# A change to a kernel

A Trainium2 kernel in Tile for eight cores. Each change is traced through the code before it is run; then its result is given, and at the end why.

## The inputs

From the reference program:

~~~python
D_MODEL = 1024
BATCH = 1
SEQ = 1024
DEPTH = 1
RET_HEADS = 4
RET_HEAD_DIM = 128
RET_WIDTH = RET_HEADS * RET_HEAD_DIM
RET_CHUNK = 128
SWA_Q_HEADS = 8
SWA_KV_HEADS = 2
SWA_HEAD_DIM = 64
SWA_WIDTH = SWA_Q_HEADS * SWA_HEAD_DIM
SWA_KV_WIDTH = SWA_KV_HEADS * SWA_HEAD_DIM
WINDOW = 128
MIX_WIDTH = RET_WIDTH + SWA_WIDTH
IN_COLS = 4 * RET_WIDTH + SWA_WIDTH + 2 * SWA_KV_WIDTH
ROPE_THETA = 10000.0
PEER_HEADS = 8
PEER_N_KEYS = 128
PEER_N_EXPERTS = PEER_N_KEYS * PEER_N_KEYS
PEER_QUERY_DIM = 256
PEER_HALF = PEER_QUERY_DIM // 2
PEER_TOPK = 16
PEER_TOKEN_BLOCK = 128
LN_EPS = 1e-5
GN_EPS = 1e-6
ALPHA = (2.0 * DEPTH) ** 0.25
BETA = (8.0 * DEPTH) ** -0.25
NEG_INF = -1e30
kernel_name = "hymba_retnet_swa_peer_deepnorm"
_drawn_inputs = setup_float32
def setup_float32(seed: int = 0) -> dict:
    key = jax.random.key(0)
    ks = jax.random.split(key, 13)
    f32 = jnp.float32
    col_scale = jnp.concatenate([
        jnp.ones((2 * RET_WIDTH,), f32),
        jnp.full((RET_WIDTH,), BETA, f32),
        jnp.ones((RET_WIDTH,), f32),
        jnp.ones((SWA_WIDTH + SWA_KV_WIDTH,), f32),
        jnp.full((SWA_KV_WIDTH,), BETA, f32),
    ])
    x = jax.random.normal(ks[0], (BATCH, SEQ, D_MODEL), f32)
    w_in = jax.random.normal(ks[1], (DEPTH, D_MODEL, IN_COLS), f32) * (D_MODEL ** -0.5) * col_scale
    ret_gn_w = 1.0 + 0.02 * jax.random.normal(ks[2], (DEPTH, RET_WIDTH), f32)
    swa_sinks = 0.5 * jax.random.normal(ks[3], (DEPTH, SWA_Q_HEADS), f32)
    w_out = jax.random.normal(ks[4], (DEPTH, MIX_WIDTH, D_MODEL), f32) * (MIX_WIDTH ** -0.5) * BETA
    ln1_w = 1.0 + 0.02 * jax.random.normal(ks[5], (DEPTH, D_MODEL), f32)
    ln1_b = 0.02 * jax.random.normal(ks[6], (DEPTH, D_MODEL), f32)
    w_pq = jax.random.normal(ks[7], (DEPTH, D_MODEL, PEER_HEADS * PEER_QUERY_DIM), f32) * (D_MODEL ** -0.5)
    peer_sub_keys = jax.random.normal(ks[8], (DEPTH, PEER_HEADS, 2, PEER_N_KEYS, PEER_HALF), f32) * (PEER_HALF ** -0.5)
    peer_u = jax.random.normal(ks[9], (DEPTH, PEER_N_EXPERTS, D_MODEL), f32) * (D_MODEL ** -0.5) * BETA
    peer_v = jax.random.normal(ks[10], (DEPTH, PEER_N_EXPERTS, D_MODEL), f32) * BETA
    ln2_w = 1.0 + 0.02 * jax.random.normal(ks[11], (DEPTH, D_MODEL), f32)
    ln2_b = 0.02 * jax.random.normal(ks[12], (DEPTH, D_MODEL), f32)
    return {"x": x, "w_in": w_in, "ret_gn_w": ret_gn_w, "swa_sinks": swa_sinks, "w_out": w_out,
            "ln1_w": ln1_w, "ln1_b": ln1_b, "w_pq": w_pq, "peer_sub_keys": peer_sub_keys,
            "peer_u": peer_u, "peer_v": peer_v, "ln2_w": ln2_w, "ln2_b": ln2_b}
def setup_float32(seed=0):
    import zlib
    import numpy as np
    out = dict(_drawn_inputs(seed))
    spreads = {}
    factors = {'ret_gn_w': 5.7, 'swa_sinks': 8.0, 'ln2_w': 2.829, 'ln2_b': 2.887}
    for name, (base, spread) in spreads.items():
        noise = np.random.default_rng([zlib.crc32(name.encode()), seed]).standard_normal(out[name].shape)
        drawn = base * np.exp(spread * noise) if base else spread * noise
        out[name] = __import__('jax').numpy.asarray(drawn.astype(out[name].dtype))
    for name, factor in factors.items():
        out[name] = (out[name] * factor).astype(out[name].dtype)
    return out
def setup_inputs():
    return {k: jnp.asarray(v).astype(jnp.bfloat16) for k, v in setup_float32(0).items()}
~~~

## The kernel

This version passes the check below.

~~~python
import numpy as np
import ml_dtypes
import concourse.bass as bass
import concourse.tile as tile
from concourse import mybir
from concourse.kernels.custom_comms.mesh import (
    tile_mesh_allgather_device,
    tile_mesh_alltoall_device,
    tile_mesh_reducescatter_device,
)
F32 = mybir.dt.float32
BF = mybir.dt.bfloat16
U32 = mybir.dt.uint32
ALU = mybir.AluOpType
ACT = mybir.ActivationFunctionType
AX = mybir.AxisListType
GROUPS = [list(range(8))]
P = 128
ALPHA = 2.0 ** 0.25
LN_EPS = 1e-5
GN_EPS = 1e-6
CORES = ("core_a", "core_b", "hbm")
PAIR_ROWS = [16 // (a + 1) for a in range(16)]
PAIR_START = [sum(PAIR_ROWS[:a]) for a in range(16)]
NPAIR = sum(PAIR_ROWS)
NS = 32
ND = P - NS
def input_shard_spec():
    return {
        "peer_v": (None, CORES, None),
    }
def _tables():
    log_g = np.log(1.0 - 2.0 ** (-5.0 - np.arange(4, dtype=np.float64)))
    t = np.arange(P, dtype=np.float64)
    def rope(pos, d):
        inv = 1.0 / (10000.0 ** (np.arange(0, d, 2, dtype=np.float64) / d))
        ang = pos[:, None] * inv[None, :]
        c, s = np.cos(ang), np.sin(ang)
        return np.concatenate([c, c], 1), np.concatenate([-s, s], 1)
    tabs, masks = [], []
    for c in range(8):
        pos = c * P + t
        cr, sr = rope(pos, 128)
        cs, ss = rope(pos, 64)
        cp, sp = rope(pos - P, 64)
        sc = 64 ** -0.5
        vs = np.exp(-(t[:, None] + 1) * log_g[None, :]) * 128 ** -0.5
        send = np.broadcast_to(np.exp(-c * P * log_g)[None, :], (P, 4))
        recv = np.broadcast_to(np.exp(c * P * log_g)[None, :], (P, 4))
        mj = np.broadcast_to((np.arange(8) < c).astype(np.float64)[None, :], (P, 8))
        eps = GN_EPS * np.exp(-2 * (t[:, None] + 1) * log_g[None, :])
        tabs.append(np.concatenate([cr, sr, cs, ss, cs * sc, ss * sc, cp, sp, vs, send, recv, mj, eps], 1))
        rel = (t[:, None] + P) - np.arange(2 * P)[None, :]
        ok = (rel >= 0) & (rel < P)
        if c == 0:
            ok = ok & (np.arange(2 * P)[None, :] >= P)
        masks.append(np.where(ok, 0.0, -1e30))
    f32 = np.stack(tabs).astype(np.float32)
    mask = np.stack(masks).astype(ml_dtypes.bfloat16)
    iota = np.broadcast_to(np.arange(P)[None, :], (P, P))
    start = np.repeat(np.broadcast_to(np.array(PAIR_START)[None, :], (P, 16)), 2, axis=1)
    dstart = np.repeat(np.broadcast_to(np.diff(np.array(PAIR_START), prepend=0)[None, :], (P, 16)), 2, axis=1)
    iota2 = np.repeat(iota, 2, axis=1)
    sel = np.zeros((P, P))
    sel[np.arange(P) % 8, np.arange(P)] = 1.0
    cst = np.concatenate([np.eye(P), np.triu(np.ones((P, P))), iota2, start, dstart, sel], 1).astype(ml_dtypes.bfloat16)
    avg = (np.arange(P)[:, None] // 8 == np.arange(P)[None, :] // 8) / 8.0
    return f32, mask, cst, avg.astype(np.float32)
def bc(ap, axis, n):
    shape = list(ap.shape)
    shape.insert(axis, n)
    return ap.unsqueeze(axis).to_broadcast(shape)
def kernel(tc, ins, outs):
    nc = tc.nc
    x, w_in, w_out, w_pq = ins["x"][0], ins["w_in"][0], ins["w_out"][0], ins["w_pq"][0]
    keys, pu, pv = ins["peer_sub_keys"][0], ins["peer_u"][0], ins["peer_v"][0]
    out = outs[0][0]
    f32_np, mask_np, cst_np, avg_np = _tables()
    NT = f32_np.shape[2]
    t_f32 = nc.inline_tensor(f32_np, "t_f32")
    t_mask = nc.inline_tensor(mask_np, "t_mask")
    t_cst = nc.inline_tensor(cst_np, "t_cst")
    t_avg = nc.inline_tensor(avg_np, "t_avg")
    V, S, G, T = nc.vector, nc.scalar, nc.gpsimd, nc.tensor
    import contextlib
    with contextlib.ExitStack() as es:
        cp = es.enter_context(tc.sbuf_pool(name="cp", bufs=1))
        big = es.enter_context(tc.sbuf_pool(name="big", bufs=1))
        es1 = es.enter_context(contextlib.ExitStack())
        wk = es1.enter_context(tc.sbuf_pool(name="p1", bufs=1))
        p1 = wk
        ps = es.enter_context(tc.psum_pool(name="ps", bufs=1))
        def psum(tag, shape, dt=F32, bufs=2):
            return ps.tile(shape, dt, name=tag, tag=tag, bufs=bufs)
        pid = nc.sync.partition_id()
        prev = nc.sync.snap(nc.s_max(pid - 1, 0)) if hasattr(nc, "s_max") else None
        early = big.tile([P, 8192], BF, name="early", tag="hA")
        wgrp = {}
        for nm, lo, hi in (("rk", 512, 1024), ("rv", 1024, 1536), ("sq", 2048, 2560), ("rq", 0, 512), ("rg", 1536, 2048),
                           ("skv", 2560, 2816)):
            wgrp[nm] = (p1.tile([P, 8, hi - lo], BF, name="w_" + nm, tag="w_" + nm), lo, hi)
        wv = w_in.rearrange("(k p) c -> p k c", p=P)
        def load_win(nm):
            t, lo, hi = wgrp[nm]
            for k in range(0, 8, 4 if nm == "skv" else 2):
                kk = k + (4 if nm == "skv" else 2)
                nc.sync.dma_start(out=t[:, k:kk, :], in_=wv[:, k:kk, lo:hi])
        xo = p1.tile([P, 1024], BF, name="xo")
        nc.sync.dma_start(out=xo[:], in_=x[bass.ds(pid * P, P), :])
        cst = cp.tile([P, cst_np.shape[1]], BF, name="cst")
        nc.sync.dma_start(out=cst[:], in_=t_cst[:, :])
        ident, triu, iota2 = cst[:, 0:128], cst[:, 128:256], cst[:, 256:512].rearrange("p (i u) -> p i u", u=2)
        startT, dstartT, sel = cst[:, 512:544], cst[:, 544:576], cst[0:8, 576:704]
        iota16 = cst[:, 256:288]
        load_win("rk")
        tab = p1.tile([P, NT], F32, name="tab")
        nc.sync.dma_start(out=tab[:], in_=t_f32[bass.ds(pid, 1), :, :].rearrange("o p n -> p (o n)"))
        o = 0
        def tk(n):
            nonlocal o
            o += n
            return tab[:, o - n:o]
        cr, sr, cs, ss, csq, ssq, cpv, spv = tk(128), tk(128), tk(64), tk(64), tk(64), tk(64), tk(64), tk(64)
        vs, send, recv, mj, epsr = tk(4), tk(4), tk(4), tk(8), tk(4)
        load_win("rv")
        xp = p1.tile([P, 1024], BF, name="xp", tag="xp")
        nc.sync.dma_start(out=xp[:], in_=x[bass.ds(((pid + 7) % 8) * P, P), :])
        load_win("skv")
        maskb = p1.tile([P, 256], BF, name="maskb")
        nc.sync.dma_start(out=maskb[:], in_=t_mask[bass.ds(pid, 1), :, :].rearrange("o p n -> p (o n)"))
        sink = cp.tile([P, 8], BF, name="sink")
        nc.sync.dma_start(out=sink[:], in_=ins["swa_sinks"][0:1, :].to_broadcast([P, 8]))
        load_win("sq")
        load_win("rq")
        gnw = p1.tile([P, 512], BF, name="gnw")
        nc.sync.dma_start(out=gnw[:], in_=ins["ret_gn_w"][0:1, :].to_broadcast([P, 512]))
        load_win("rg")
        wout = p1.tile([P, 8, 1024], BF, name="wout")
        wov = w_out.rearrange("(k p) c -> p k c", p=P)
        for k in (4, 5, 6, 7, 0, 1, 2, 3):
            nc.sync.dma_start(out=wout[:, k, :], in_=wov[:, k, :])
        lnc = cp.tile([8, 4, 128], BF, name="lnc")
        for i, nm in enumerate(("ln1_w", "ln1_b", "ln2_w", "ln2_b")):
            nc.sync.dma_start(out=lnc[:, i, :], in_=ins[nm][0].rearrange("(k p) -> k p", p=P))
        UT = big.tile([P, 16, 8, 128], BF, name="UT", tag="UT")
        ust = []
        for i, nm in enumerate(("rk", "rv", "sq", "rq")):
            ust.append(p1.tile([P, 4, 1024], BF, name=f"ust{i}", tag="w_" + nm))
            for j in range(4):
                nc.sync.dma_start(out=ust[i][:, j, :], in_=pu[bass.ds(pid * 2048 + (4 * i + j) * P, P), :])
        keyn = p1.tile([P, 16, 128], BF, name="keyn", tag="w_skv")
        nc.sync.dma_start(out=keyn[:], in_=keys.rearrange("h q k d -> (h q k) d").rearrange("(p r) d -> p r d", p=P))
        avg = cp.tile([P, P], F32, name="avg")
        nc.sync.dma_start(out=avg[:], in_=t_avg[:, :])
        wpq = big.tile([P, 8, 2048], BF, name="wpq", tag="R3")
        wpv = w_pq.rearrange("(k p) c -> p k c", p=P)
        wpd = []
        for i in range(4):
            for k in range(0, 8, 2):
                wpd.append(nc.sync.dma_start(out=wpq[:, k:k + 2, 512 * i:512 * (i + 1)],
                                             in_=wpv[:, k:k + 2, 512 * i:512 * (i + 1)]))
        halfn = cp.tile([P, 16], F32, name="halfn")
        G.memset(halfn[:], -0.5)
        es_m = es1.enter_context(contextlib.ExitStack())
        ET = mybir.EngineType
        es_m.enter_context(tc.manual_schedule(engines={ET.PE, ET.DVE, ET.Activation}))
        def transpose8(dst, src_ap, eng, n=8):
            tp = psum("tp", [P, n, 128], BF)
            for k in range(n):
                T.transpose(tp[:, k, :], src_ap[:, k * 128:(k + 1) * 128], ident)
            if eng is S:
                S.copy(dst, tp[:])
            else:
                V.tensor_copy(dst, tp[:])
        def ut(i, eng):
            transpose8(UT[:, i, :, :], ust[i // 4][:, i % 4, :], eng)
        xT = p1.tile([P, 8, 128], BF, name="xT")
        transpose8(xT[:], xo[:], V)
        mI = p1.tile([P, 7, 128], BF, name="mI")
        for j in range(7):
            V.tensor_scalar(mI[:, j, :], ident, mj[:, j:j + 1], None, op0=ALU.mult)
        def proj(nm, src):
            t, lo, hi = wgrp[nm]
            pj = psum("pj", [P, 512], F32, bufs=3)
            for k in range(8):
                T.matmul(pj[:, 0:hi - lo], src[:, k, :], t[:, k, :], start=(k == 0), stop=(k == 7))
            return pj
        def rope(dst, src, H, D, ct, st, add=None):
            s4 = src.rearrange("p (h d) -> p h d", h=H)
            hd = D // 2
            t1 = wk.tile([P, H, D], F32, name="rp1", tag="rp1", bufs=2)
            t2 = wk.tile([P, H, D], F32, name="rp2", tag="rp2", bufs=2)
            V.tensor_tensor(t1[:], s4, bc(ct, 1, H), op=ALU.mult)
            V.tensor_tensor(t2[:, :, 0:hd], s4[:, :, hd:D], bc(st[:, 0:hd], 1, H), op=ALU.mult)
            V.tensor_tensor(t2[:, :, hd:D], s4[:, :, 0:hd], bc(st[:, hd:D], 1, H), op=ALU.mult)
            (add or G).tensor_tensor(dst.rearrange("p (h d) -> p h d", h=H), t1[:], t2[:], op=ALU.add)
        rk = p1.tile([P, 512], BF, name="rk")
        pj = proj("rk", xT)
        rope(rk[:], pj[:], 4, 128, cr, sr)
        vn = p1.tile([P, 4, 128], BF, name="vn")
        pj = proj("rv", xT)
        V.tensor_tensor(vn[:], pj[:].rearrange("p (h d) -> p h d", h=4), bc(vs, 2, 128), op=ALU.mult)
        kvp = psum("mm", [P, 512], bufs=3)
        for h in range(4):
            T.matmul(kvp[:, h * 128:(h + 1) * 128], rk[:, h * 128:(h + 1) * 128], vn[:, h, :], start=True, stop=True)
        kvm = p1.tile([P, 512], BF, name="kvm")
        V.tensor_tensor(kvm[:].rearrange("p (h d) -> p h d", h=4), kvp[:].rearrange("p (h d) -> p h d", h=4),
                        bc(send, 2, 128), op=ALU.mult)
        kva = early[:, 0:4096].rearrange("p (a b) -> p a b", a=8)
        tile_mesh_allgather_device(tc, kva, kvm[:], "R p f -> S p R f", replica_groups=GROUPS)
        qkT = p1.tile([P, 8, 128], BF, name="qkT")
        tp = psum("tp", [P, 8, 128], BF)
        for h in range(4):
            T.transpose(tp[:, h, :], rk[:, h * 128:(h + 1) * 128], ident)
        S.copy(qkT[:, 4:8, :], tp[:, 0:4, :])
        xpT = p1.tile([P, 8, 128], BF, name="xpT")
        transpose8(xpT[:], xp[:], S)
        sk = p1.tile([P, 2, 128], BF, name="sk")
        sv = p1.tile([P, 2, 128], BF, name="sv")
        for i, (src, ct, st) in enumerate(((xpT, cpv, spv), (xT, cs, ss))):
            pj = proj("skv", src)
            rope(sk[:, i, :], pj[:, 0:128], 2, 64, ct, st)
            S.copy(sv[:, i, :], pj[:, 128:256])
        sq = p1.tile([P, 512], BF, name="sq")
        pj = proj("sq", xT)
        rope(sq[:], pj[:], 8, 64, csq, ssq, V)
        skT = p1.tile([64, 2, 256], BF, name="skT")
        tp = psum("tp", [64, 8, 128], BF)
        for kvh in range(2):
            for i in range(2):
                T.transpose(tp[:, 2 * kvh + i, :], sk[:, i, kvh * 64:(kvh + 1) * 64], ident)
        S.copy(skT[:].rearrange("p k (i t) -> p (k i) t", i=2), tp[:, 0:4, :])
        mx = cp.tile([P, 8], F32, name="mx")
        nmx = cp.tile([P, 8], F32, name="nmx")
        sm = cp.tile([P, 8], F32, name="sm")
        pT = early[:, 6144:8192].rearrange("p (a b c) -> p a b c", a=8, b=2)
        pbs = {}
        def scores(hh):
            sp = psum("mm", [P, 2, 256], bufs=3)
            for j in range(2):
                h = 2 * hh + j
                T.matmul(sp[:, j, :], sqT[:, h, :], skT[:, h // 4, :], start=True, stop=False)
                T.matmul(sp[:, j, :], ident, maskb[:], start=False, stop=True)
            c = slice(2 * hh, 2 * hh + 2)
            V.tensor_reduce(mx[:, c], sp[:], axis=AX.X, op=ALU.max)
            V.tensor_tensor(mx[:, c], mx[:, c], sink[:, c], op=ALU.max)
            V.tensor_scalar(nmx[:, c], mx[:, c], -1.0, None, op0=ALU.mult)
            pb = wk.tile([P, 2, 256], BF, name="pb", tag="pb", bufs=4)
            for j in range(2):
                h = 2 * hh + j
                S.activation(pb[:, j, :], sp[:, j, :], ACT.Exp, bias=nmx[:, h:h + 1], accum_out=sm[:, h:h + 1])
            pbs[hh] = pb
        def ptrans(hh):
            tp = psum("tp", [P, 8, 128], BF)
            for j in range(2):
                for i in range(2):
                    T.transpose(tp[:, 2 * j + i, :], pbs[hh][:, j, i * 128:(i + 1) * 128], ident)
            V.tensor_copy(pT[:, 2 * hh:2 * hh + 2, :, :].rearrange("p a b t -> p (a b) t"), tp[:, 0:4, :])
        rq = p1.tile([P, 512], BF, name="rq")
        pj = proj("rq", xT)
        sqT = p1.tile([64, 8, 128], BF, name="sqT")
        tp = psum("tp", [64, 8, 128], BF)
        for h in range(8):
            T.transpose(tp[:, h, :], sq[:, h * 64:(h + 1) * 64], ident)
        V.tensor_copy(sqT[:], tp[:])
        rope(rq[:], pj[:], 4, 128, cr, sr, V)
        for hh in range(3):
            scores(hh)
        stp = psum("pj", [P, 512], bufs=3)
        for j in range(7):
            T.matmul(stp[:], mI[:, j, :], kva[:, j, :], start=(j == 0), stop=(j == 6))
        pjg = proj("rg", xT)
        tp = psum("tp", [P, 8, 128], BF)
        for h in range(4):
            T.transpose(tp[:, h, :], rq[:, h * 128:(h + 1) * 128], ident)
        V.tensor_copy(qkT[:, 0:4, :], tp[:, 0:4, :])
        st = p1.tile([P, 4, 128], BF, name="st")
        V.tensor_tensor(st[:], stp[:].rearrange("p (h d) -> p h d", h=4), bc(recv, 2, 128), op=ALU.mult)
        scores(3)
        scp = psum("mm", [P, 4, 128], bufs=3)
        for h in range(4):
            T.matmul(scp[:, h, :], qkT[:, 4 + h, :], qkT[:, h, :], start=True, stop=True)
        scT = p1.tile([P, 4, 128], BF, name="scT")
        V.tensor_tensor(scT[:], scp[:], bc(triu, 1, 4), op=ALU.mult)
        sg = p1.tile([P, 512], F32, name="sg")
        th = wk.tile([P, 512], F32, name="th", tag="rp1", bufs=2)
        ptrans(0)
        ptrans(1)
        es8 = cp.tile([P, 8], F32, name="es8")
        V.tensor_tensor(es8[:], sink[:], mx[:], op=ALU.subtract)
        S.activation(es8[:], es8[:], ACT.Exp)
        yp = psum("mm", [P, 4, 128], bufs=3)
        for h in range(4):
            T.matmul(yp[:, h, :], scT[:, h, :], vn[:, h, :], start=True, stop=False)
            T.matmul(yp[:, h, :], qkT[:, h, :], st[:, h, :], start=False, stop=True)
        S.activation(th[:], pjg[:], ACT.Tanh, scale=0.5)
        gs = cp.tile([P, 4, 6], F32, name="gs")
        ga = cp.tile([P, 4, 2], F32, name="ga")
        grs = cp.tile([P, 4], F32, name="grs")
        for h in range(4):
            V.bn_stats(gs[:, h, :], yp[:, h, :])
        V.tensor_scalar(th[:], th[:], 1.0, 0.5, op0=ALU.add, op1=ALU.mult)
        for h in range(4):
            V.bn_aggr(ga[:, h, :], gs[:, h, :])
        V.tensor_tensor(grs[:], ga[:, :, 1], epsr, op=ALU.add)
        G.tensor_tensor(grs[:], grs[:], halfn[:, 0:4], op=ALU.pow)
        V.tensor_tensor(sg[:], th[:], pjg[:], op=ALU.mult)
        G.tensor_tensor(sg[:], sg[:], gnw[:], op=ALU.mult)
        ptrans(2)
        ptrans(3)
        V.tensor_tensor(sm[:], sm[:], es8[:], op=ALU.add)
        V.reciprocal(sm[:], sm[:])
        for i in range(2):
            ut(i, S)
        ymix = p1.tile([P, 1024], BF, name="ymix", tag="xp")
        yo = psum("mm", [P, 512], bufs=3)
        for h in range(8):
            for i in range(2):
                T.matmul(yo[:, h * 64:(h + 1) * 64], pT[:, h, i, :], sv[:, i, (h // 4) * 64:(h // 4 + 1) * 64],
                         start=(i == 0), stop=(i == 1))
        yr = wk.tile([P, 4, 128], F32, name="yr", tag="rp2", bufs=2)
        V.tensor_tensor(ymix[:, 512:1024].rearrange("p (h d) -> p h d", h=8), yo[:].rearrange("p (h d) -> p h d", h=8),
                        bc(sm[:], 2, 64), op=ALU.mult)
        for h in range(4):
            V.tensor_scalar(yr[:, h, :], yp[:, h, :], ga[:, h, 0:1], grs[:, h:h + 1], op0=ALU.subtract, op1=ALU.mult)
        V.tensor_tensor(ymix[:, 0:512], yr[:].rearrange("p h d -> p (h d)"), sg[:], op=ALU.mult)
        yT = p1.tile([P, 8, 128], BF, name="yT", tag="xpT")
        r1 = cp.tile([P, 1024], F32, name="r1")
        ls = cp.tile([P, 2, 6], F32, name="ls")
        la = cp.tile([P, 2], F32, name="la")
        lr = cp.tile([P, 1], F32, name="lr")
        lnT = cp.tile([P, 2, 8], F32, name="lnT")
        po = [psum("pj", [P, 512], F32, bufs=3) for n in range(2)]
        ut(2, S)
        for half in (1, 0):
            tp = psum("tp", [P, 4, 128], BF)
            for k in range(4):
                kk = 4 * half + k
                T.transpose(tp[:, k, :], ymix[:, kk * 128:(kk + 1) * 128], ident)
            if half:
                S.copy(yT[:, 4:8, :], tp[:])
                ut(3, S)
            else:
                V.tensor_copy(yT[:, 0:4, :], tp[:])
        for n in range(2):
            for k in (4, 5, 6, 7, 0, 1, 2, 3):
                T.matmul(po[n][:], yT[:, k, :], wout[:, k, n * 512:(n + 1) * 512], start=(k == 4), stop=(k == 3))
        for n in range(2):
            rst = V.scalar_tensor_tensor(r1[:, n * 512:(n + 1) * 512], xo[:, n * 512:(n + 1) * 512], ALPHA, po[n][:],
                                   op0=ALU.mult, op1=ALU.add)
            V.bn_stats(ls[:, n, :], r1[:, n * 512:(n + 1) * 512])
            if n == 0:
                rst0 = rst
        tp = psum("tp", [P, 8, 128], BF)
        for i in range(2):
            T.transpose(tp[:, 0, i * 8:(i + 1) * 8], lnc[:, i, :], ident[0:8, 0:8])
        S.copy(lnT[:].rearrange("p a b -> p (a b)"), tp[:, 0, 0:16])
        for i in range(4, 7):
            ut(i, S)
        V.bn_aggr(la[:], ls[:].rearrange("p a b -> p (a b)"))
        V.tensor_scalar(lr[:], la[:, 1:2], LN_EPS, None, op0=ALU.add)
        G.tensor_tensor(lr[:], lr[:], halfn[:, 0:1], op=ALU.pow)
        xn = p1.tile([P, 1024], BF, name="xn", tag="sg")
        for n in range(2):
            V.tensor_scalar(xn[:, n * 512:(n + 1) * 512], r1[:, n * 512:(n + 1) * 512], la[:, 0:1], lr[:],
                            op0=ALU.subtract, op1=ALU.mult)
        hT = cp.tile([P, 8, 128], BF, name="hT")
        tph = [psum("tp", [P, 4, 128], BF) for i in range(2)]
        for k in range(8):
            T.transpose(tph[k // 4][:, k % 4, :], xn[:, k * 128:(k + 1) * 128], ident)
        for k in range(4):
            lasth = V.tensor_scalar(hT[:, k, :], tph[0][:, k, :], lnT[:, 0, k:k + 1], lnT[:, 1, k:k + 1],
                                    op0=ALU.mult, op1=ALU.add)
            S.activation(hT[:, k + 4, :], tph[1][:, k, :], ACT.Identity, scale=lnT[:, 0, k + 4:k + 5],
                         bias=lnT[:, 1, k + 4:k + 5])
        hA = big.tile([P, 8, 1024], BF, name="hA", tag="hA")
        tile_mesh_allgather_device(tc, hA[:], hT[:].rearrange("p k t -> p (k t)"), "R p f -> S p R f", replica_groups=GROUPS)
        hA4 = hA[:].rearrange("p r (k t) -> p r k t", k=8)
        mk = cp.tile([P, 2], BF, name="mk")
        mark = G.tensor_copy(mk[0:1, 0:1], hA[0:1, 7, 1023:1024])
        for i, d in enumerate(wpd):
            if i >= 4:
                tc.add_manual_dep(d.ins, (rst0 if i < 9 else lasth if i < 11 else mark).ins.name,
                                  mybir.DependencyInfo(mybir.DependencyClass.Sync, mybir.DependencyReason.DATA),
                                  reason="leave the queues to the exchange")
        nb1 = cp.tile([P, 1], F32, name="nb1")
        V.scalar_tensor_tensor(nb1[:], la[:, 0:1], -1.0, lr[:], op0=ALU.mult, op1=ALU.mult)
        keyT = cp.tile([P, 16, 128], BF, name="keyT")
        for i in range(2):
            transpose8(keyT[:].rearrange("p q (k r) -> p r (q k)", r=16)[:, 8 * i:8 * i + 8, :],
                       keyn[:, 8 * i:8 * i + 8, :].rearrange("p a b -> p (a b)"), S if i else V)
        for i in range(7, 16):
            ut(i, S if i % 2 else V)
        es_m.close()
        es1.close()
        p2 = es.enter_context(tc.sbuf_pool(name="p2", bufs=1, reuse_waits="tile"))
        wk = p2
        qT = p2.tile([P, 16, 128], BF, name="qT", tag="ob")
        hB = p2.tile([P, 1024], BF, name="hB")
        h4 = p2.tile([P, 8, 4, NS], BF, name="h4", tag="oa")
        V.tensor_copy(h4[:], bc(hT[:, :, ND:P], 2, 4))
        transpose8(hB[:].rearrange("p (k d) -> p k d", k=8), h4[:].rearrange("p k g t -> p (k g t)"), S)
        for b in range(4):
            pj = psum("pj", [P, 4, 128], F32, bufs=3)
            for j in range(4):
                hp = 4 * b + j
                for k in range(8):
                    T.matmul(pj[:, j, :], wpq[:, k, hp * 128:(hp + 1) * 128], hT[:, k, :], start=(k == 0), stop=(k == 7))
            qcopy = S.copy(qT[:, 4 * b:4 * b + 4, :], pj[:])
        sc = p2.tile([P, 16, 128], F32, name="sc", tag="sc")
        for b in range(4):
            pj = psum("mm", [P, 4, 128], F32, bufs=3)
            for j in range(4):
                hp = 4 * b + j
                T.matmul(pj[:, j, :], qT[:, hp, :], keyT[:, hp, :], start=True, stop=True)
            S.copy(sc[:, 4 * b:4 * b + 4, :], pj[:])
        lnp = psum("mm", [P, 4, 128], bufs=3)
        T.matmul(lnp[:], sel, lnc[:], start=True, stop=True)
        lnR = cp.tile([P, 4, 128], F32, name="lnR")
        S.copy(lnR[:], lnp[:])
        rn = S.activation(r1[:], r1[:], ACT.Identity, scale=lr[:], bias=nb1[:])
        tc.add_manual_dep(rn.ins if hasattr(rn, "ins") else rn, (qcopy.ins if hasattr(qcopy, "ins") else qcopy).name,
                          mybir.DependencyInfo(mybir.DependencyClass.NoSync, mybir.DependencyReason.DATA), reason="after the exchange")
        hdram = nc.dram_tensor("hdram", [1024 * P], F32)
        nc.sync.dma_start(out=hdram[:].rearrange("(p f) -> p f", p=P), in_=r1[:])
        hres = cp.tile([P, 8, 128], F32, name="hres")
        nc.sync.dma_start(out=hres[:], in_=hdram[:].rearrange("(j q f) -> q j f", q=P, f=128))
        G.tensor_tensor(hres[:], hres[:], bc(lnR[:, 0, :], 1, 8), op=ALU.mult)
        G.tensor_tensor(hres[:], hres[:], bc(lnR[:, 1, :], 1, 8), op=ALU.add)
        G.tensor_scalar(hres[:], hres[:], ALPHA, 0.0, op0=ALU.mult, op1=ALU.add)
        Vw = big.tile([P, 16, 1024], BF, name="Vw", tag="R3")
        for i in range(4):
            nc.sync.dma_start(out=Vw[:, 4 * i:4 * i + 4, :], in_=pv.rearrange("(i p) d -> p i d", p=P)[:, 4 * i:4 * i + 4, :])
        top = p2.tile([P, 16, 16], F32, name="top")
        idx = p2.tile([P, 16, 16], U32, name="idx")
        for hp in range(16):
            w2 = wk.tile([P, 128], F32, name="w2", tag="w2", bufs=2)
            V.max(top[:, hp, 0:8], sc[:, hp, :])
            V.max_index(idx[:, hp, 0:8], top[:, hp, 0:8], sc[:, hp, :])
            V.match_replace(w2[:], top[:, hp, 0:8], sc[:, hp, :], -3.0e38)
            V.max(top[:, hp, 8:16], w2[:])
            V.max_index(idx[:, hp, 8:16], top[:, hp, 8:16], w2[:])
        top4 = top[:].rearrange("p (h q) k -> p h q k", q=2)
        s1, s2 = top4[:, :, 0, :], top4[:, :, 1, :]
        cand = p2.tile([P, 8, NPAIR], F32, name="cand")
        for a in range(5):
            n, s0 = PAIR_ROWS[a], PAIR_START[a]
            V.tensor_tensor(cand[:, :, s0:s0 + n], s2[:, :, 0:n], s1[:, :, a:a + 1].to_broadcast([P, 8, n]), op=ALU.add)
        V.tensor_tensor(cand[:, :, 36:42].rearrange("p h (a b) -> p h a b", a=3), bc(s1[:, :, 5:8], 3, 2),
                        bc(s2[:, :, 0:2], 2, 3), op=ALU.add)
        V.tensor_tensor(cand[:, :, 42:50], s1[:, :, 8:16], s2[:, :, 0:1].to_broadcast([P, 8, 8]), op=ALU.add)
        tv = p2.tile([P, 8, 16], F32, name="tv")
        posi = p2.tile([P, 8, 16], U32, name="posi")
        for h in range(8):
            w3 = wk.tile([P, NPAIR], F32, name="w3", tag="w3", bufs=2)
            V.max(tv[:, h, 0:8], cand[:, h, :])
            V.max_index(posi[:, h, 0:8], tv[:, h, 0:8], cand[:, h, :])
            V.match_replace(w3[:], tv[:, h, 0:8], cand[:, h, :], -3.0e38)
            V.max(tv[:, h, 8:16], w3[:])
            V.max_index(posi[:, h, 8:16], tv[:, h, 8:16], w3[:])
        ge = p2.tile([P, 8, 16], F32, name="ge")
        gz = p2.tile([P, 8], F32, name="gz")
        V.tensor_tensor(ge[:], tv[:], tv[:, :, 0:1].to_broadcast([P, 8, 16]), op=ALU.subtract)
        S.activation(ge[:], ge[:], ACT.Exp)
        V.tensor_reduce(gz[:], ge[:], axis=AX.X, op=ALU.add)
        V.reciprocal(gz[:], gz[:])
        gate = p2.tile([P, 128], BF, name="gate")
        V.tensor_tensor(gate[:].rearrange("p (h j) -> p h j", h=8), ge[:], bc(gz[:], 2, 16), op=ALU.mult)
        idx2 = p2.tile([P, 16, 16, 2], BF, name="idx2")
        V.tensor_copy(idx2[:], bc(idx[:], 3, 2))
        idx2h = idx2[:].rearrange("p (h q) a u -> p h q (a u)", q=2)
        pos = p2.tile([P, 128], BF, name="pos")
        V.tensor_copy(pos[:], posi[:].rearrange("p h j -> p (h j)"))
        d1 = p2.tile([P, 8, 32], BF, name="d1")
        V.tensor_copy(d1[:, :, 0:2], idx2h[:, :, 0, 0:2])
        V.tensor_tensor(d1[:, :, 2:32], idx2h[:, :, 0, 2:32], idx2h[:, :, 0, 0:30], op=ALU.subtract)
        cmpt = p2.tile([P, 4096], BF, name="cmpt", tag="ob")
        cmp = cmpt[:, 0:2048].rearrange("p (m a u) -> p m a u", a=16, u=2)
        prod = p2.tile([P, 64, 16, 2], BF, name="prod", tag="oa")
        ib = p2.tile([P, 2, 128], BF, name="ib")
        stj = p2.tile([P, 128], BF, name="stj")
        tr = [cmpt[:, 4096 - 256 * n:4096 - 128 * n].rearrange("p (m a u) -> p m a u", a=n, u=2) for n in (8, 4, 2)]
        cmpf = cmp.rearrange("p m a u -> p m (a u)")
        cmph = cmp.rearrange("p (h m) a u -> p h m (a u)", h=8)
        prodf = prod[:].rearrange("p m a u -> p m (a u)")
        prodh = prod[:].rearrange("p (h m) a u -> p h m (a u)", h=8)
        def pairs(ap):
            return bc(ap.rearrange("p (m u) -> p m u", u=2), 2, 16)
        def total(dst):
            src = prod[:]
            for t in tr:
                V.tensor_tensor(t, src[:, :, 0::2, :], src[:, :, 1::2, :], op=ALU.add)
                src = t
            V.tensor_tensor(dst.rearrange("p (m u) -> p m u", u=2), src[:, :, 0, :], src[:, :, 1, :], op=ALU.add)
        V.tensor_tensor(cmp, pairs(pos[:]), bc(startT.rearrange("p (a u) -> p a u", u=2), 1, 64), op=ALU.is_ge)
        V.tensor_tensor(prodf, cmpf, bc(dstartT, 1, 64), op=ALU.mult)
        total(stj[:])
        bj = p2.tile([P, 128], BF, name="bj")
        V.tensor_tensor(bj[:], pos[:], stj[:], op=ALU.subtract)
        V.tensor_tensor(prodh, cmph, bc(d1[:], 2, 8), op=ALU.mult)
        total(ib[:, 0, :])
        V.tensor_tensor(cmp, pairs(bj[:]), bc(iota16.rearrange("p (a u) -> p a u", u=2), 1, 64), op=ALU.is_equal)
        V.tensor_tensor(prodh, cmph, bc(idx2h[:, :, 1, :], 2, 8), op=ALU.mult)
        total(ib[:, 1, :])
        ef = p2.tile([P, 128], F32, name="ef")
        eu = p2.tile([P, 128], U32, name="eu")
        eR = p2.tile([P, NS], U32, name="eR")
        V.scalar_tensor_tensor(ef[:], ib[:, 0, :], 128.0, ib[:, 1, :],
                               op0=ALU.mult, op1=ALU.add)
        V.tensor_copy(eu[:], ef[:])
        for g in range(4):
            nc.sync.dma_start(out=eR[g * NS:(g + 1) * NS, :], in_=eu[ND:P, g * NS:(g + 1) * NS])
        uacc = p2.tile([P, NS], F32, name="uacc")
        uact = p2.tile([P, NS], BF, name="uact")
        ag = p2.tile([P, 128], BF, name="ag")
        V.memset(ag[:], 0.0)
        kT = p2.tile([P, 3, 128], BF, name="kT")
        tp = psum("tp", [P, 8, 128], BF)
        T.transpose(tp[:, 0, :], ib[:, 0, :], ident)
        T.transpose(tp[:, 1, :], ib[:, 1, :], ident)
        T.transpose(tp[:, 2, :], gate[:], ident)
        V.tensor_copy(kT[:], tp[:, 0:3, :])
        NPC = 4
        TP = P // NPC
        Wr, sends = {}, {}
        gx = p2.tile([P, 4, 1024], BF, name="gx", tag="wr3")
        gts = {}
        def gather(lo, hi):
            for i in range(lo, hi):
                if i % 8 < 4:
                    gt = p2.tile([P, 1024], BF, name="gt", tag="gt", bufs=4)[:]
                else:
                    gt = gx[:, i % 4, :]
                G.indirect_dma_start(gt, None, pu[:, :], bass.IndirectOffsetOnAxis(eR[:, i:i + 1], 0))
                gts[i] = gt
        def dots(lo, hi):
            for i in range(lo, hi):
                gt = gts[i]
                if i < 24 or i % 2:
                    V.tensor_tensor(gt, gt, hB[:], op=ALU.mult)
                    S.activation(gt, gt, ACT.Copy, accum_out=uacc[:, i:i + 1])
                else:
                    V.scalar_tensor_tensor(gt, gt, 1.0, hB[:], op0=ALU.mult, op1=ALU.mult,
                                           accum_out=uacc[:, i:i + 1])
        def gelu_gathered():
            S.activation(uact[:], uacc[:], ACT.Gelu)
            for g in range(4):
                nc.sync.dma_start(out=ag[ND:P, g * NS:(g + 1) * NS], in_=uact[g * NS:(g + 1) * NS, :])
        def gathered_gates():
            V.tensor_tensor(ag[:], ag[:], gate[:], op=ALU.mult)
            tp = psum("tp", [P, 8, 128], BF)
            T.transpose(tp[:, 0, :], ag[:], ident)
            V.tensor_copy(kT[:, 2, ND:P], tp[:, 0, ND:P])
        def gate_block(c):
            wsend = wk.tile([P, 128, TP], BF, name="wsend", tag="sc")
            oa = wk.tile([P, TP // 2, 128, 2], BF, name="oa", tag="oa")
            ob = wk.tile([P, TP // 2, 128, 2], BF, name="ob", tag="ob")
            io = bc(iota2, 1, TP // 2)
            def kx(m):
                return bc(kT[:, m, c * TP:(c + 1) * TP].rearrange("p (t u) -> p t u", u=2), 2, 128)
            V.tensor_tensor(ob[:], io, kx(1), op=ALU.is_equal)
            V.tensor_tensor(oa[:], io, kx(0), op=ALU.is_equal)
            V.tensor_tensor(oa[:], oa[:], kx(2), op=ALU.mult)
            for t0 in range(0, TP, 4):
                wp = psum("mm", [P, 4, 128], F32, bufs=3)
                for u in range(4):
                    t = t0 + u
                    T.matmul(wp[:, u, :], ob[:, t // 2, :, t % 2], oa[:, t // 2, :, t % 2], start=True, stop=True)
                S.copy(wsend[:, :, t0:t0 + 4].rearrange("p i t -> p t i"), wp[:])
            sends[c] = wsend
        def send(c):
            Wr[c] = p2.tile([P, 8, 16 * TP], BF, name=f"wr{c}", tag=f"wr{c}")
            tile_mesh_alltoall_device(tc, Wr[c][:], sends[c][:].rearrange("p (s i) t -> p s (i t)", s=8), replica_groups=GROUPS)
        gG = p2.tile([P, 16, 8, ND], BF, name="gG")
        for i in range(16):
            for g in range(2):
                pj = psum("pj", [P, 512], F32, bufs=3)
                for k in range(8):
                    T.matmul(pj[:, 0:4 * ND].rearrange("p (r t) -> p r t", r=4), UT[:, i, k, :],
                             hA4[:, 4 * g:4 * g + 4, k, 0:ND], start=(k == 0), stop=(k == 7))
                S.activation(gG[:, i, 4 * g:4 * g + 4, :].rearrange("p r t -> p (r t)"), pj[:, 0:4 * ND], ACT.Gelu)
        late = big.tile([P, 8, 1024], BF, name="late", tag="hA")
        yall = big.tile([P, 8, 8, 128], BF, name="yall", tag="UT")
        ov = out.rearrange("(r j p) (c f) -> (p c) r j f", j=8, p=16, f=128)
        ams, parts, ffns, youts = {}, {}, {}, {}
        def mask(j):
            c, off = (16 * j) // TP, (16 * j) % TP
            w4 = Wr[c][:].rearrange("p r (i t) -> p i r t", i=16)[:, :, :, off:off + 16]
            am = late[:, 2 * (j % 2):2 * (j % 2) + 2, :].rearrange("p a (i r t) -> p (a i) r t", i=8, r=8)
            if 16 * j < ND:
                V.tensor_tensor(am, gG[:, :, :, 16 * j:16 * j + 16], w4, op=ALU.mult)
            else:
                V.tensor_copy(am, w4)
            ams[j] = am
        def down(j, mid=None):
            part = late[:, 4 + j % 4, :]
            for n in range(2):
                op = psum("pj", [P, 512], F32, bufs=3)
                for i in range(16):
                    T.matmul(op[:], ams[j][:, i, :, :].rearrange("p r t -> p (r t)"), Vw[:, i, n * 512:(n + 1) * 512],
                             start=(i == 0), stop=(i == 15))
                S.copy(part[:, n * 512:(n + 1) * 512], op[:])
                if n == 0 and mid:
                    mid()
            ffns[j] = p2.tile([P, 128], BF, name="ffn", tag="ffn", bufs=5)
            tile_mesh_reducescatter_device(tc, ffns[j][:], part, "R (S p) (c f) -> S (p c) f", sizes={"f": 128},
                                           replica_groups=GROUPS)
        nst = {}
        def norm2a(j):
            z = p2.tile([P, 128], F32, name="z", tag="z", bufs=3)
            st6 = p2.tile([P, 6], F32, name="st6", tag="st6", bufs=3)
            ma = p2.tile([P, 2], F32, name="ma", tag="ma", bufs=3)
            mv = p2.tile([P, 2], F32, name="mv", tag="mv", bufs=3)
            V.tensor_tensor(z[:], hres[:, j, :], ffns[j][:], op=ALU.add)
            V.bn_stats(st6[:], z[:])
            V.bn_aggr(ma[:], st6[:])
            V.scalar_tensor_tensor(ma[:, 1:2], ma[:, 0:1], ma[:, 0:1], ma[:, 1:2], op0=ALU.mult, op1=ALU.add)
            nst[j] = z, ma, mv
        def norm2b(j, yo_):
            z, ma, mv = nst[j]
            mp = psum("tp", [P, 2], F32)
            T.matmul(mp[:], avg[:], ma[:], start=True, stop=True)
            V.tensor_copy(mv[:], mp[:])
            nv = p2.tile([P, 1], F32, name="nv", tag="nv", bufs=2)
            V.scalar_tensor_tensor(nv[:], mv[:, 0:1], mv[:, 0:1], mv[:, 1:2], op0=ALU.mult, op1=ALU.subtract)
            V.tensor_scalar(nv[:], nv[:], -1.0, LN_EPS, op0=ALU.mult, op1=ALU.add)
            G.tensor_tensor(nv[:], nv[:], halfn[:, 0:1], op=ALU.pow)
            V.tensor_scalar(z[:], z[:], mv[:, 0:1], nv[:], op0=ALU.subtract, op1=ALU.mult)
            V.tensor_tensor(z[:], z[:], lnR[:, 2, :], op=ALU.mult)
            V.tensor_tensor(yo_, z[:], lnR[:, 3, :], op=ALU.add)
        def store(js, yout):
            ya = yall[:].rearrange("p a b f -> p (a b f)")[:, js[0] * 1024:(js[-1] + 1) * 1024].rearrange("p (r x) -> p r x", r=8)
            tile_mesh_allgather_device(tc, ya, yout[:].rearrange("p j f -> p (j f)"), "R p f -> S p R f",
                                       replica_groups=GROUPS, stream="out")
            for jj, j in enumerate(js):
                nc.sync.dma_start(out=ov[:, :, j, :], in_=ya.rearrange("p r (j f) -> p r j f", f=128)[:, :, jj, :])
        with tc.manual_schedule(engines={ET.DVE, ET.Pool, ET.PE, ET.Activation}):
            def dg(lo, hi):
                for i in range(lo, hi):
                    dots(i, i + 1)
                    if i + 8 < NS:
                        gather(i + 8, i + 9)
            def block(c):
                with tc.high_priority():
                    gate_block(c)
            def seq(*fs):
                def run():
                    for f in fs:
                        f()
                return run
            GR = [[0, 1, 2, 3], [4, 5], [6, 7]]
            youts = [p2.tile([P, len(js), 128], BF, name=f"yout{i}", tag=f"yout{i}") for i, js in enumerate(GR)]
            ysl = {j: youts[i][:, jj, :] for i, js in enumerate(GR) for jj, j in enumerate(js)}
            gather(0, 8)
            block(0)
            dg(0, 4)
            send(0)
            dg(4, 8)
            block(1)
            dg(8, 12)
            send(1)
            dg(12, 16)
            mask(0)
            mask(1)
            down(0)
            block(2)
            dg(16, 20)
            send(2)
            mask(2)
            down(1, lambda: dg(20, 24))
            dg(24, 28)
            mask(3)
            down(2, lambda: (dg(28, NS), gelu_gathered()))
            mask(4)
            down(3, gathered_gates)
            down(4, lambda: (block(3), send(3)))
            mask(5)
            for j in range(3):
                norm2a(j)
            down(5, lambda: [norm2b(j, ysl[j]) for j in range(3)])
            mask(6)
            mask(7)
            norm2a(3)
            down(6, lambda: (norm2b(3, ysl[3]), store(GR[0], youts[0])))
            norm2a(4)
            norm2a(5)
            down(7, lambda: (norm2b(4, ysl[4]), norm2b(5, ysl[5]), store(GR[1], youts[1])))
            for j in (6, 7):
                norm2a(j)
                norm2b(j, ysl[j])
            store(GR[2], youts[2])
~~~

## The check

Each version is built for the chip and then run in the instruction-level simulator with its race detector on. The run must end, and the outputs must be finite and agree with the reference within bounds. A version can fail by a data race, a semaphore race, a deadlock, NaN or inf, wrong values, a read of memory that it has not written, or a refusal by the build. The simulator fills memory that was never written with NaN and refuses most reads of bytes that still belong to an earlier tile. Tile gives a tile its slot at its first write; tiles of one tag take their slots in the order in which the code first writes them, while other ready work may be reordered; a deadlock over slots is found when the kernel is built.

## Change 1, to the kernel above

~~~diff
--- before.py
+++ after.py
@@ -137,7 +137,7 @@
         load_win("rg")
         wout = p1.tile([P, 8, 1024], BF, name="wout")
         wov = w_out.rearrange("(k p) c -> p k c", p=P)
-        for k in (4, 5, 6, 7, 0, 1, 2, 3):
+        for k in range(8):
             nc.sync.dma_start(out=wout[:, k, :], in_=wov[:, k, :])
         lnc = cp.tile([8, 4, 128], BF, name="lnc")
         for i, nm in enumerate(("ln1_w", "ln1_b", "ln2_w", "ln2_b")):
@@ -266,50 +266,49 @@
         rope(rq[:], pj[:], 4, 128, cr, sr, V)
         for hh in range(3):
             scores(hh)
+        tp = psum("tp", [P, 8, 128], BF)
+        for h in range(4):
+            T.transpose(tp[:, h, :], rq[:, h * 128:(h + 1) * 128], ident)
+        V.tensor_copy(qkT[:, 0:4, :], tp[:, 0:4, :])
         stp = psum("pj", [P, 512], bufs=3)
         for j in range(7):
             T.matmul(stp[:], mI[:, j, :], kva[:, j, :], start=(j == 0), stop=(j == 6))
-        pjg = proj("rg", xT)
-        tp = psum("tp", [P, 8, 128], BF)
-        for h in range(4):
-            T.transpose(tp[:, h, :], rq[:, h * 128:(h + 1) * 128], ident)
-        V.tensor_copy(qkT[:, 0:4, :], tp[:, 0:4, :])
+        scp = psum("mm", [P, 4, 128], bufs=3)
+        for h in range(4):
+            T.matmul(scp[:, h, :], qkT[:, 4 + h, :], qkT[:, h, :], start=True, stop=True)
         st = p1.tile([P, 4, 128], BF, name="st")
         V.tensor_tensor(st[:], stp[:].rearrange("p (h d) -> p h d", h=4), bc(recv, 2, 128), op=ALU.mult)
-        scores(3)
-        scp = psum("mm", [P, 4, 128], bufs=3)
-        for h in range(4):
-            T.matmul(scp[:, h, :], qkT[:, 4 + h, :], qkT[:, h, :], start=True, stop=True)
         scT = p1.tile([P, 4, 128], BF, name="scT")
         V.tensor_tensor(scT[:], scp[:], bc(triu, 1, 4), op=ALU.mult)
+        scores(3)
+        pjg = proj("rg", xT)
+        yp = psum("mm", [P, 4, 128], bufs=3)
+        for h in range(4):
+            T.matmul(yp[:, h, :], scT[:, h, :], vn[:, h, :], start=True, stop=False)
+            T.matmul(yp[:, h, :], qkT[:, h, :], st[:, h, :], start=False, stop=True)
+        es8 = cp.tile([P, 8], F32, name="es8")
+        V.tensor_tensor(es8[:], sink[:], mx[:], op=ALU.subtract)
         sg = p1.tile([P, 512], F32, name="sg")
         th = wk.tile([P, 512], F32, name="th", tag="rp1", bufs=2)
+        S.activation(th[:], pjg[:], ACT.Tanh, scale=0.5)
+        S.activation(es8[:], es8[:], ACT.Exp)
         ptrans(0)
         ptrans(1)
-        es8 = cp.tile([P, 8], F32, name="es8")
-        V.tensor_tensor(es8[:], sink[:], mx[:], op=ALU.subtract)
-        S.activation(es8[:], es8[:], ACT.Exp)
-        yp = psum("mm", [P, 4, 128], bufs=3)
-        for h in range(4):
-            T.matmul(yp[:, h, :], scT[:, h, :], vn[:, h, :], start=True, stop=False)
-            T.matmul(yp[:, h, :], qkT[:, h, :], st[:, h, :], start=False, stop=True)
-        S.activation(th[:], pjg[:], ACT.Tanh, scale=0.5)
         gs = cp.tile([P, 4, 6], F32, name="gs")
         ga = cp.tile([P, 4, 2], F32, name="ga")
         grs = cp.tile([P, 4], F32, name="grs")
         for h in range(4):
             V.bn_stats(gs[:, h, :], yp[:, h, :])
-        V.tensor_scalar(th[:], th[:], 1.0, 0.5, op0=ALU.add, op1=ALU.mult)
         for h in range(4):
             V.bn_aggr(ga[:, h, :], gs[:, h, :])
         V.tensor_tensor(grs[:], ga[:, :, 1], epsr, op=ALU.add)
         G.tensor_tensor(grs[:], grs[:], halfn[:, 0:4], op=ALU.pow)
-        V.tensor_tensor(sg[:], th[:], pjg[:], op=ALU.mult)
-        G.tensor_tensor(sg[:], sg[:], gnw[:], op=ALU.mult)
         ptrans(2)
         ptrans(3)
         V.tensor_tensor(sm[:], sm[:], es8[:], op=ALU.add)
         V.reciprocal(sm[:], sm[:])
+        V.scalar_tensor_tensor(th[:], th[:], 1.0, gnw[:], op0=ALU.add, op1=ALU.mult)
+        V.scalar_tensor_tensor(sg[:], pjg[:], 0.5, th[:], op0=ALU.mult, op1=ALU.mult)
         for i in range(2):
             ut(i, S)
         ymix = p1.tile([P, 1024], BF, name="ymix", tag="xp")
@@ -319,11 +318,12 @@
                 T.matmul(yo[:, h * 64:(h + 1) * 64], pT[:, h, i, :], sv[:, i, (h // 4) * 64:(h // 4 + 1) * 64],
                          start=(i == 0), stop=(i == 1))
         yr = wk.tile([P, 4, 128], F32, name="yr", tag="rp2", bufs=2)
+        for h in range(4):
+            V.scalar_tensor_tensor(yr[:, h, :], yp[:, h, :], ga[:, h, 0:1], sg[:, h * 128:(h + 1) * 128],
+                                   op0=ALU.subtract, op1=ALU.mult)
+        V.tensor_tensor(ymix[:, 0:512].rearrange("p (h d) -> p h d", h=4), yr[:], bc(grs[:], 2, 128), op=ALU.mult)
         V.tensor_tensor(ymix[:, 512:1024].rearrange("p (h d) -> p h d", h=8), yo[:].rearrange("p (h d) -> p h d", h=8),
                         bc(sm[:], 2, 64), op=ALU.mult)
-        for h in range(4):
-            V.tensor_scalar(yr[:, h, :], yp[:, h, :], ga[:, h, 0:1], grs[:, h:h + 1], op0=ALU.subtract, op1=ALU.mult)
-        V.tensor_tensor(ymix[:, 0:512], yr[:].rearrange("p h d -> p (h d)"), sg[:], op=ALU.mult)
         yT = p1.tile([P, 8, 128], BF, name="yT", tag="xpT")
         r1 = cp.tile([P, 1024], F32, name="r1")
         ls = cp.tile([P, 2, 6], F32, name="ls")
@@ -332,19 +332,19 @@
         lnT = cp.tile([P, 2, 8], F32, name="lnT")
         po = [psum("pj", [P, 512], F32, bufs=3) for n in range(2)]
         ut(2, S)
-        for half in (1, 0):
+        for half in (0, 1):
             tp = psum("tp", [P, 4, 128], BF)
             for k in range(4):
                 kk = 4 * half + k
                 T.transpose(tp[:, k, :], ymix[:, kk * 128:(kk + 1) * 128], ident)
             if half:
-                S.copy(yT[:, 4:8, :], tp[:])
+                V.tensor_copy(yT[:, 4:8, :], tp[:])
+            else:
+                S.copy(yT[:, 0:4, :], tp[:])
                 ut(3, S)
-            else:
-                V.tensor_copy(yT[:, 0:4, :], tp[:])
         for n in range(2):
-            for k in (4, 5, 6, 7, 0, 1, 2, 3):
-                T.matmul(po[n][:], yT[:, k, :], wout[:, k, n * 512:(n + 1) * 512], start=(k == 4), stop=(k == 3))
+            for k in range(8):
+                T.matmul(po[n][:], yT[:, k, :], wout[:, k, n * 512:(n + 1) * 512], start=(k == 0), stop=(k == 7))
         for n in range(2):
             rst = V.scalar_tensor_tensor(r1[:, n * 512:(n + 1) * 512], xo[:, n * 512:(n + 1) * 512], ALPHA, po[n][:],
                                    op0=ALU.mult, op1=ALU.add)
@@ -379,8 +379,8 @@
         mk = cp.tile([P, 2], BF, name="mk")
         mark = G.tensor_copy(mk[0:1, 0:1], hA[0:1, 7, 1023:1024])
         for i, d in enumerate(wpd):
-            if i >= 4:
-                tc.add_manual_dep(d.ins, (rst0 if i < 9 else lasth if i < 11 else mark).ins.name,
+            if i >= 6:
+                tc.add_manual_dep(d.ins, (lasth if i < 8 else mark).ins.name,
                                   mybir.DependencyInfo(mybir.DependencyClass.Sync, mybir.DependencyReason.DATA),
                                   reason="leave the queues to the exchange")
         nb1 = cp.tile([P, 1], F32, name="nb1")
@@ -536,7 +536,7 @@
         def dots(lo, hi):
             for i in range(lo, hi):
                 gt = gts[i]
-                if i < 24 or i % 2:
+                if i % 2:
                     V.tensor_tensor(gt, gt, hB[:], op=ALU.mult)
                     S.activation(gt, gt, ACT.Copy, accum_out=uacc[:, i:i + 1])
                 else:
@@ -607,10 +607,10 @@
                                            replica_groups=GROUPS)
         nst = {}
         def norm2a(j):
-            z = p2.tile([P, 128], F32, name="z", tag="z", bufs=3)
-            st6 = p2.tile([P, 6], F32, name="st6", tag="st6", bufs=3)
-            ma = p2.tile([P, 2], F32, name="ma", tag="ma", bufs=3)
-            mv = p2.tile([P, 2], F32, name="mv", tag="mv", bufs=3)
+            z = p2.tile([P, 128], F32, name="z", tag="z", bufs=4)
+            st6 = p2.tile([P, 6], F32, name="st6", tag="st6", bufs=4)
+            ma = p2.tile([P, 2], F32, name="ma", tag="ma", bufs=4)
+            mv = p2.tile([P, 2], F32, name="mv", tag="mv", bufs=4)
             V.tensor_tensor(z[:], hres[:, j, :], ffns[j][:], op=ALU.add)
             V.bn_stats(st6[:], z[:])
             V.bn_aggr(ma[:], st6[:])
@@ -620,14 +620,13 @@
             z, ma, mv = nst[j]
             mp = psum("tp", [P, 2], F32)
             T.matmul(mp[:], avg[:], ma[:], start=True, stop=True)
+            nv = p2.tile([P, 1], F32, name="nv", tag="nv", bufs=2)
             V.tensor_copy(mv[:], mp[:])
-            nv = p2.tile([P, 1], F32, name="nv", tag="nv", bufs=2)
             V.scalar_tensor_tensor(nv[:], mv[:, 0:1], mv[:, 0:1], mv[:, 1:2], op0=ALU.mult, op1=ALU.subtract)
             V.tensor_scalar(nv[:], nv[:], -1.0, LN_EPS, op0=ALU.mult, op1=ALU.add)
             G.tensor_tensor(nv[:], nv[:], halfn[:, 0:1], op=ALU.pow)
-            V.tensor_scalar(z[:], z[:], mv[:, 0:1], nv[:], op0=ALU.subtract, op1=ALU.mult)
-            V.tensor_tensor(z[:], z[:], lnR[:, 2, :], op=ALU.mult)
-            V.tensor_tensor(yo_, z[:], lnR[:, 3, :], op=ALU.add)
+            V.scalar_tensor_tensor(z[:], z[:], mv[:, 0:1], lnR[:, 2, :], op0=ALU.subtract, op1=ALU.mult)
+            V.scalar_tensor_tensor(yo_, z[:], nv[:], lnR[:, 3, :], op0=ALU.mult, op1=ALU.add)
         def store(js, yout):
             ya = yall[:].rearrange("p a b f -> p (a b f)")[:, js[0] * 1024:(js[-1] + 1) * 1024].rearrange("p (r x) -> p r x", r=8)
             tile_mesh_allgather_device(tc, ya, yout[:].rearrange("p j f -> p (j f)"), "R p f -> S p R f",
@@ -657,11 +656,11 @@
             send(0)
             dg(4, 8)
             block(1)
-            dg(8, 12)
+            dg(8, 11)
             send(1)
-            dg(12, 16)
             mask(0)
             mask(1)
+            dg(11, 16)
             down(0)
             block(2)
             dg(16, 20)
@@ -675,16 +674,17 @@
             down(3, gathered_gates)
             down(4, lambda: (block(3), send(3)))
             mask(5)
-            for j in range(3):
+            for j in range(4):
                 norm2a(j)
-            down(5, lambda: [norm2b(j, ysl[j]) for j in range(3)])
             mask(6)
+            down(5, lambda: [norm2b(j, ysl[j]) for j in range(4)])
             mask(7)
-            norm2a(3)
-            down(6, lambda: (norm2b(3, ysl[3]), store(GR[0], youts[0])))
+            store(GR[0], youts[0])
             norm2a(4)
             norm2a(5)
-            down(7, lambda: (norm2b(4, ysl[4]), norm2b(5, ysl[5]), store(GR[1], youts[1])))
+            down(6, lambda: (norm2b(4, ysl[4]), norm2b(5, ysl[5])))
+            store(GR[1], youts[1])
+            down(7)
             for j in (6, 7):
                 norm2a(j)
                 norm2b(j, ysl[j])
~~~

### Trace

1. The diff, hunk by hunk.
 - `wout` load order becomes `range(8)`.
 - Middle of phase one: `qkT` query half moved before `stp`; `scp` before `scores(3)`; `pjg` and `yp` later; `th`/`sg` now two `V.scalar_tensor_tensor`; `yr` multiplied by `sg` first, then by `grs`. Tags `tp`, `pj`, `mm`, `rp1`, `rp2`, `sg`, `xp`.
 - `yT` halves swapped, with the engines of their copies; the output matmuls run k 0..7.
 - `wpd` waits begin at 6.
 - `dots` takes the accumulating form for every even i.
 - `z`, `st6`, `ma`, `mv` go from 3 to 4 slots; `norm2b` is fused.
 - `dg`, `mask`, `norm2`, `store` calls are reordered.

2. `wout`: each `po` group has `start=(k == 0)`, `stop=(k == 7)` and the loop runs 0..7. The start flag stays on the first matmul issued. Bytes of `wout` are the same whichever row loads first.

3. `pj`, three slots. First writes: rk 0, rv 1, skv 2, skv 0, sq 1, rq 2, `stp` 0, `pjg` 1, `po[0]` 2, `po[1]` 0. `pjg` follows sq, whose readers are in `rope(sq...)`. `po[1]` follows `stp`, read by the `st` multiply far earlier. No slot waits for an instruction behind it on its own engine.

4. `mm`, three slots. `kvp` 0, sp0 1, sp1 2, sp2 0, `scp` 1, sp3 2, `yp` 0, `yo` 1. Could PE at `scp` wait for something behind it? It needs the `exp` reads of sp0 and the `V.tensor_copy(qkT[:, 0:4...])`; both are emitted earlier and need only earlier PE work. sp3 needs sp1's exps, `yp` sp2's, `yo` the `scT` read of `scp`. On DVE, `st` then `scT` precede the reductions of `scores(3)`, and PE issues `stp`, `scp`, sp3 in that order. The chain runs forward.

5. Reads moved earlier. `scp` reads `qkT[:, 4:8]` (S copy after the first exchange) and `[:, 0:4]` (now just before `stp`). `yp` reads `scT`, `vn`, `qkT`, `st`, all written above it. `es8` subtracts all eight columns of `mx`; `scores(3)`, which writes columns 6..7, precedes it. `ptrans(2)` and `ptrans(3)` come after all four `pb` tiles, with four slots.

6. Values of the gate. `th` = (tanh+1)·gnw, `sg` = (0.5·pjg)·th: the old product regrouped. `yr` = (yp − mean)·sg, then `ymix` = yr·grs broadcast on axis 2 to [P,4,128]. Operands: `pjg` or `yp` is the only PSUM tensor in its instruction, matching the Trainium skill's PSUM page, which allows one PSUM input for VectorE. All SBUF inputs start at partition 0, so no quadrant mismatch. The Tanh read and the DVE read of `pjg`'s bank are ordered through `th`.

7. `rp1`: rk 0, sk 1, sk 0, sq 1, rq 0, `th` 1. `rp2`: `yr` 1, after sq. `xn` takes the tag of `sg`, last read by the `yr` loop. `ymix` takes `xp`, read only by the `xpT` transposes. These release in order.

8. `tp` around `yT`: ut(2) a, half 0 b, ut(3) a, half 1 b. ACT runs the ut(2) copy, the `yT[:, 0:4]` copy, the ut(3) copy; half 1 on PE waits for the second of these. No wait points backwards, and `po` reads all of `yT` afterwards.

9. `wpd`: loads 4 and 5 lose their wait. Does that wait protect any bytes? `wpq` is the first tile of tag `R3`, with 16 loads to disjoint regions, so the stated reason, leaving queues to the exchange, is only speed. Loads 6, 7 wait for `lasth`, the rest for `mark`, both already used as targets.

10. `dots`, trips i=0, 11, 30. i=0 now uses `scalar_tensor_tensor` with `accum_out=uacc[:, 0:1]`; i=30 already did, with the same dtypes. i=11 still multiplies and lets ACT sum. All 32 columns are written once before `gelu_gathered`.

11. Gathers: `dg(8,11)` issues 16..18, then `dg(11,16)` 19..23. Gather 19 goes to a `gt` slot last held by 11, whose dots is emitted just before. Moving `mask(0)`/`mask(1)` ahead of dots(11) makes DVE wait for `Wr[0]` and all of `gG`, and for release of `hA` by `late`. `gG` needs PE matmuls of `UT` and `hA4`, and ACT Gelus; none needs dots(11). Masks 0 and 1 use c=0, hence only `send(0)`. No cycle appears.

12. `mask(6)` before `down(5)`: j%2=0 writes `late[0:2]`, read by `down(4)`, emitted earlier. c=3, so `Wr[3]` from `send(3)` inside `down(4)`. PE may enter `down(5)` meanwhile: `ams[5]` sits in `late[2:4]`. At norm2b the third `mp` needs the DVE copy of the first, which waits for `mask(6)`, which waits for `down(4)` and the exchange of block 3. Both are earlier on every core.

13. Four norms in flight: four slots each of `z`, `st6`, `ma`, `mv`. norm2a(4) reuses slot 0 after norm2b(0) in `down(5)`. `ffn` with five: the scatter of `down(5)` reuses ffns[0], read by norm2a(0) before. norm2a(5) reads ffns[5], produced at the end of `down(5)`. The stores find youts 0..3 and then 4, 5 written, and collective order (store 0, scatter 6, store 1, scatter 7) is unchanged.

14. `norm2b`: z = (z−mean)·w, output = z·nv + b; same algebra. `nv` is written before use despite the moved `tile()` call.

15. Space in phase two, bytes per partition, padded to 32. `big`: 16384+32768+32768 = 81920. `cp`: about 19968. `p2`, after the change: ob, oa, sc 24576; hB 2048; gx/wr3 8192; wr0..2 24576; gt 8192; gG 24576; topk and index tiles about 14176; ffn 1280; z 2048, st6, ma, mv 128 each; nv 64 leave, with youts 2048, about 112 KB.

16. The last item is not exact enough. Small p2 tiles: top, idx, w2 3072; cand 1600; w3 448; tv, posi, ge 1536; gz 32; gate 256; idx2 1024; pos 256; d1, ib 1024; stj, bj 512; ef, eu 1024; eR, uacc, uact 320; ag 256; kT 768: 12128, correcting 14176. With 24576+2048+8192+24576+8192+24576 = 92160, plus 1280+2432+64+2048 = 5824, p2 is 110112. Total 81920+19968+110112 = 212000. The Trainium skill's SBUF page gives about 208 KiB usable, about 212,800. The growth is 512+3·32 = 608, leaving about 800. Any scratch inside the exchange helpers is not printed.

17. Forecast: no fault is found. The riskiest accesses are `mask(6)` moved ahead of `down(5)`, closed by `down(4)` and `send(3)` preceding it, and the fourth `z` slot, which fits with about 800 bytes to spare. A refusal for space is the leading remaining risk. The version should pass.

Verdict before the run: it passes the check (chance of passing: 80 in 100).

### Result

The version passed the check.

## Why change 1 passed

A near version deadlocked:

~~~text
concourse.bass_interp.DeadlockException: Deadlock detected!
Tile tp_2235 (needed by I-2236, InstMatmult from kernel.py::622) is waiting for a slot of tag 'tp' (without tag= or offset=, a tile's tag is its name) of pool 'ps' (bufs=2); all of that tag's slots are held by tp_2217, tp_2226.
Tile z_2190 (needed by I-2194, InstTensorTensor from kernel.py::614) is waiting for a slot of tag 'z' (without tag= or offset=, a tile's tag is its name) of pool 'p2' (bufs=3); all of that tag's slots are held by z_2166, z_2174, z_2182.
If the tiles on a line above must be live at the same time, raise bufs= for their tag or give some of them another tag.
[cut]
~~~

From that version to this one:

~~~diff
--- before.py
+++ after.py
@@ -608,8 +608,8 @@
         nst = {}
         def norm2a(j):
-            z = p2.tile([P, 128], F32, name="z", tag="z", bufs=3)
-            st6 = p2.tile([P, 6], F32, name="st6", tag="st6", bufs=3)
-            ma = p2.tile([P, 2], F32, name="ma", tag="ma", bufs=3)
-            mv = p2.tile([P, 2], F32, name="mv", tag="mv", bufs=3)
+            z = p2.tile([P, 128], F32, name="z", tag="z", bufs=4)
+            st6 = p2.tile([P, 6], F32, name="st6", tag="st6", bufs=4)
+            ma = p2.tile([P, 2], F32, name="ma", tag="ma", bufs=4)
+            mv = p2.tile([P, 2], F32, name="mv", tag="mv", bufs=4)
             V.tensor_tensor(z[:], hres[:, j, :], ffns[j][:], op=ALU.add)
             V.bn_stats(st6[:], z[:])
~~~

The version holds where `for j in range(4): norm2a(j)` now precedes every `norm2b`. Each `norm2a(j)` first writes a `z` tile that stays live until `norm2b(j)` reads it for the last time, in `V.scalar_tensor_tensor(yo_, z[:], nv[:], ...)`. DVE is under `tc.manual_schedule`, so it keeps code order: four `norm2a`, `mask(6)`, then the four `norm2b`. Four `z` tiles must be live together, and `bufs=4` provides exactly four.

The near version differs only by `bufs=3` on `z`, `st6`, `ma` and `mv`. Its message shows `z_2190` waiting while `z_2166`, `z_2174` and `z_2182` hold all slots. Their release needs `norm2b`, which stands behind the blocked `norm2a(3)` on DVE. The same block likely explains the `tp` line: two `mp` tiles hold both slots because `V.tensor_copy(mv[:], mp[:])` cannot run, so the third `mp` waits. That second wait follows from the first; `tp` remains at two here.

In the kernel before the change, only three `norm2a` ran before `norm2b(0)`, so three slots sufficed.

The deciding rule is that a tile takes a free slot at its first write and frees it after its last access; the message states the slot wait. The deadlock was met before any chip run.

The trace in hindsight. The forecast was right. Step 13 decided it: "four slots each of `z`, `st6`, `ma`, `mv`", with `norm2a(4)` reusing slot 0 after `norm2b(0)`. It did not spell out that three slots would deadlock.

One number is false: step 15's "about 14176" for the small tiles. They sum to 12128, as step 16 already corrects, giving 110112 bytes for `p2` rather than "about 112 KB". Step 1 is also wrong that `yp` comes later: `pjg` does, but the `yp` matmuls stood after `ptrans(1)` and now stand before `ptrans(0)`, so they moved earlier, as step 5 treats them. Recounted, 81920, 19968, 212000 and 608 stand, as do the rotations in steps 3, 4 and 7.

The pass settles that the build finds space and that steps 11 and 12 close no cycle. The space total still leaves out unprinted helper scratch, as step 16 said. Step 9's claim that the removed waits concern "only speed" rests on a reason string, supported by disjoint first writes.

To carry over. When a change runs more producer calls before their consumers on an engine kept in code order, count the tiles live from first write to last read and compare that with `bufs` for every tag the producer writes.
